# A change to a kernel

A Trainium2 kernel in raw Bass. Each change is traced through the code before it is run; then its result is given, and at the end why.

## The inputs

From the reference program:

~~~python
D_MODEL = 1024
BATCH = 1
SEQ = 512
DEPTH = 2
CHUNK = 64
N_MIXERS = 4
Q_BLOCK = 128
EPS = 1e-6
NEG_INF = -1e30
CONV_WIDTH = 3
MLA_HEADS = 16
MLA_Q_LORA = 256
MLA_KV_LORA = 256
MLA_NOPE = 64
MLA_ROPE = 32
MLA_V = 64
ROPE_THETA = 10000.0
GMLP_BLOCK = 128
GMLP_HALF = 2 * D_MODEL
GMLP_GROUPS = 8
GMLP_GC = GMLP_HALF // GMLP_GROUPS
SWA_WINDOW = 128
WIN_CHUNKS = SWA_WINDOW // CHUNK
WIN_KEYS = WIN_CHUNKS * CHUNK
SWA_Q_HEADS = 16
SWA_KV_HEADS = 4
SWA_GROUP = SWA_Q_HEADS // SWA_KV_HEADS
SWA_HD = 64
REL_BUCKETS = 32
REL_MAX_DIST = 128
FFN_HIDDEN = ((8 * D_MODEL + 3 * 256 - 1) // (3 * 256)) * 256
kernel_name = "hybrid_chunk_causal_interleaved_trunk"
_drawn_inputs = setup_inputs
def setup_inputs(seed: int = 0) -> dict:
    key = jax.random.key(seed)
    ks = iter(jax.random.split(key, 40))
    f32 = jnp.float32
    def w(shape, fan_in):
        return jax.random.normal(next(ks), shape, f32) * fan_in ** -0.5
    def gain(shape):
        return 1.0 + 0.05 * jax.random.normal(next(ks), shape, f32)
    na, nb, ncm, nd = (n_layers_of(m) for m in range(N_MIXERS))
    d = D_MODEL
    return {
        "x": jax.random.normal(next(ks), (BATCH, SEQ, d), f32),
        "norm_mix_g": gain((DEPTH, d)),
        "norm_ffn_g": gain((DEPTH, d)),
        "ffn_w_gate": w((DEPTH, d, FFN_HIDDEN), d),
        "ffn_w_up": w((DEPTH, d, FFN_HIDDEN), d),
        "ffn_w_down": w((DEPTH, FFN_HIDDEN, d), FFN_HIDDEN),
        "final_norm_g": gain((d,)),
        "rel_bias": 0.5 * jax.random.normal(next(ks), (REL_BUCKETS, SWA_Q_HEADS), f32),
        "conv_w_in": w((na, d, 3 * d), d),
        "conv_w": w((na, CONV_WIDTH, d), CONV_WIDTH),
        "conv_w_out": w((na, d, d), d),
        "mla_w_dq": w((nb, d, MLA_Q_LORA), d),
        "mla_q_norm_g": gain((nb, MLA_Q_LORA)),
        "mla_w_uq": w((nb, MLA_Q_LORA, MLA_HEADS * (MLA_NOPE + MLA_ROPE)), MLA_Q_LORA),
        "mla_w_dkv": w((nb, d, MLA_KV_LORA + MLA_ROPE), d),
        "mla_kv_norm_g": gain((nb, MLA_KV_LORA)),
        "mla_w_ukv": w((nb, MLA_KV_LORA, MLA_HEADS * (MLA_NOPE + MLA_V)), MLA_KV_LORA),
        "mla_w_o": w((nb, MLA_HEADS * MLA_V, d), MLA_HEADS * MLA_V),
        "gmlp_w_in": w((ncm, d, 2 * GMLP_HALF), d),
        "gmlp_ln_g": gain((ncm, GMLP_HALF)),
        "gmlp_ln_b": 0.02 * jax.random.normal(next(ks), (ncm, GMLP_HALF), f32),
        "gmlp_w_s": w((ncm, GMLP_GROUPS, GMLP_BLOCK, GMLP_BLOCK), GMLP_BLOCK),
        "gmlp_b_s": gain((ncm, GMLP_GROUPS, GMLP_BLOCK)),
        "gmlp_w_out": w((ncm, GMLP_HALF, d), GMLP_HALF),
        "swa_w_qkv": w((nd, d, (SWA_Q_HEADS + 2 * SWA_KV_HEADS) * SWA_HD), d),
        "swa_sinks": jax.random.normal(next(ks), (nd, SWA_Q_HEADS), f32),
        "swa_w_o": w((nd, SWA_Q_HEADS * SWA_HD, d), SWA_Q_HEADS * SWA_HD),
    }
def setup_inputs(seed=0):
    import zlib
    import numpy as np
    out = dict(_drawn_inputs(seed))
    spreads = {}
    factors = {'mla_q_norm_g': 8.0, 'mla_kv_norm_g': 8.0}
    for name, (base, spread) in spreads.items():
        noise = np.random.default_rng([zlib.crc32(name.encode()), seed]).standard_normal(out[name].shape)
        drawn = base * np.exp(spread * noise) if base else spread * noise
        out[name] = __import__('jax').numpy.asarray(drawn.astype(out[name].dtype))
    for name, factor in factors.items():
        out[name] = (out[name] * factor).astype(out[name].dtype)
    return out
~~~

## The kernel

This version passes the check below. Parts that the changes do not touch are left out, as marked.

~~~python
from contextlib import ExitStack
import concourse.bass as bass
from concourse import mybir
F32 = mybir.dt.float32
F32R = mybir.dt.float32r
ACT = mybir.ActivationFunctionType
ALU = mybir.AluOpType
ds = bass.ds
P = 128
EPS = 1e-6
TILE_BANKS = 4
STAT_BANK = 7
def make_plan(n_hidden):
    shape = {
        "conv_in": (3, 8, [0, 1, 2], 3, [0, 1, 2]),
# ... lines 16 to 22 stand in the diff
        "ffn1": (4, n_hidden // 2, [0, 1, 2, 3], 4, [0, 1, 2, 3]),
        "down1": (8, 4, [0, 1, 2, 3] * 2, 2, [0, 1]),
    }
    plan = {"shape": shape, "unit0": {}, "tile0": {"load": 0}, "home": []}
    slots, prev_unit, nth = [], [], []
    last, count = {}, {}
    banks = [t % TILE_BANKS for t in range(8)]
    for name, (ub, n, unit_slots, tb, tile_banks) in shape.items():
        plan["unit0"][name] = len(slots)
        plan["tile0"][name] = len(banks)
# ... lines 33 to 46 left out
    after, trigger = {}, -1
# ... lines 48 to 50 left out
    plan.update(slots=slots, prev_unit=prev_unit, nth=nth, prev_tile=prev_tile, after=after,
                units=len(slots), tiles=len(banks))
    return plan
def trunk_kernel(nc, w, consts, out):
    x_dram = w["x"].rearrange("b s d -> (b s) d")
    out_dram = out.rearrange("b s d -> (b s) d")
    S, D = x_dram.shape
    F = w["ffn_w_gate"].shape[2]
    DC = D // P
    FC = F // P
    TB = S // P
    HEADS, NOPE, ROPE, VD = 16, 64, 32, 64
    QK = NOPE + ROPE
    HALF = ROPE // 2
    LORA = w["mla_w_dq"].shape[2]
    LC = LORA // P
    SCALE = float(QK) ** -0.5
    PAIRS = HEADS // 2
    PAIR_SRC = 2 * QK
    assert (S, D, DC, TB, LC) == (512, 1024, 8, 4, 2) and FC % 2 == 0
    plan = make_plan(FC)
    U0, T0, shape = plan["unit0"], plan["tile0"], plan["shape"]
# ... lines 73 to 84 left out
    with ExitStack() as ctx:
# ... lines 86 to 89 left out
        def place(name, dims, dt, offset=None):
            size = 4
            for n in dims[1:]:
                size *= n
            size = -(-size // 32) * 32
            if offset is None:
                offset = cursor[0]
                cursor[0] += size
            assert offset + size <= ARENA
            return nc.alloc_sbuf_tensor_at(name, dims, dt, offset=base + offset), offset, offset + size
        xT, _, _ = place("xT", [P, DC, S], F32)
        xg_hi, XG, _ = place("xg_hi", [P, DC, S], F32R)
        xg_lo, _, XG_END = place("xg_lo", [P, DC, S], F32R)
        hid_hi, HID, _ = place("hid_hi", [P, FC, S], F32R)
        hid_lo, HL, HID_END = place("hid_lo", [P, FC, S], F32R)
        wgt_hi, _, _ = place("wgt_hi", [P, 4, 1024], F32R)
        wgt_lo, _, _ = place("wgt_lo", [P, 4, 1024], F32R)
        raw, _, _ = place("raw", [P, 4, 1024], F32)
        inv, _, _ = place("inv", [P, S], F32)
        sq_sum, _, _ = place("sq_sum", [P, S], F32)
        sq, SQ, _ = place("sq", [P, S], F32)
        root, _, _ = place("root", [P, S], F32, SQ)
        ident_t, _, _ = place("ident", [P, P], F32)
        ident = ident_t[:, :]
        ones, _, _ = place("ones", [P, P], F32)
        gain, _, _ = place("gain", [P, G_ROWS], F32)
        small, _, _ = place("small", [P, 64], F32)
        _, TMP, _ = place("tmp_region", [P, 5 * S + 2], F32)
        c_r, _, e = place("c_r", [P, S], F32, TMP)
        x_r, _, e = place("x_r", [P, S], F32, e)
        z, _, e = place("z", [P, S + 2], F32, e)
        cv, _, e = place("cv", [P, S], F32, e)
        y, _, e = place("y", [P, S], F32, e)
        gate_r, _, e = place("gate_r", [P, S], F32, TMP)
        up_r, _, e = place("up_r", [P, S], F32, e)
        act, _, e = place("act", [P, S], F32, e)
        h, _, e = place("h", [P, S], F32, e)
        q_T, _, e = place("q_T", [P, 2, S], F32, TMP)
# ... lines 128 to 133 stand in the diff
        FREE_HI, FREE_LO = HID + (LAT + 2 * LC) * S * 4, HL + (LAT + 2 * LC) * S * 4
        k_T, _, e = place("k_T", [QK, HEADS, S], F32, XG)
        assert e <= XG_END
        v_nat, _, e = place("v_nat", [P, TB, HEADS * VD], F32, FREE_HI)
        v_head, _, e = place("v_head", [P, 2, TB, VD], F32, e)
# ... lines 139 to 144 stand in the diff
        assert e2 <= HID_END
        prob_T, _, e = place("prob_T", [P, 1, L_COLS], F32, e)
        prob_T2, _, e3 = place("prob_T2", [P, 1, L_COLS], F32, cursor[0])
        cursor[0] = e3
        prob_Ts = [prob_T, prob_T2]
        assert e <= HID_END
        o_nat, _, e = place("o_nat", [P, TB, D], F32, XG)
        o_chunk, _, e = place("o_chunk", [P, 2, S], F32, TMP)
        mx, neg_mx, sums, rec = (small[:, 8 * n:8 * n + 8].rearrange("p (b j) -> p b j", b=2) for n in range(4))
        root_c, inv_c = small[:, 32:32 + TB], small[:, 40:40 + TB]
        ps = ctx.enter_context(nc.psum_tensor("ps", [P, 8, 512], F32))
        def sem(name):
            return ctx.enter_context(nc.semaphore(name))
        ident_in, tables_in, gain_in = sem("ident_in"), sem("tables_in"), sem("gain_in")
        x_in = [sem(f"x_in{c}") for c in range(4)]
        raw_in = [sem(f"raw_in{s}") for s in range(4)]
        w_hi, w_lo, w_used = sem("w_hi"), sem("w_lo"), sem("w_used")
        ones_set, z_pad, gain_turned, gain_ready = sem("ones_set"), sem("z_pad"), sem("gain_turned"), sem("gain_ready")
        x_turned = sem("x_turned")
        tile_free = sem("tile_free")
        x_hi, x_lo = sem("x_hi"), sem("x_lo")
        sq_zero, sq_new, sq_added = sem("sq_zero"), sem("sq_new"), sem("sq_added")
        stat_done, root_done, inv_done = sem("stat_done"), sem("root_done"), sem("inv_done")
# ... lines 168 to 174 stand in the diff
        q_prod, q_nope, q_rope, q_step = sem("q_prod"), sem("q_nope"), sem("q_rope"), sem("q_step")
        s_prod, s_read, mx_neg, exp_done = sem("s_prod"), sem("s_read"), sem("mx_neg"), sem("exp_done")
        rec_done, p_ready, p_turned = sem("rec_done"), sem("p_ready"), sem("p_turned")
        pt_dve, pt_act, v_ready, pv_done = sem("pt_dve"), sem("pt_act"), sem("v_ready"), sem("pv_done")
        o_hi, o_lo = sem("o_hi"), sem("o_lo")
        out_scaled, out_turned, out_nat, stored = (sem("out_scaled"), sem("out_turned"),
                                                              sem("out_nat"), sem("stored"))
        out_final = [sem("out_final_even"), sem("out_final_odd")]
        passed = {e.engine: sem(f"passed_{n}") for n, e in (("sp", nc.sync), ("pool", nc.gpsimd), ("dve", nc.vector))}
        def wait(eng, semaphore, value):
            if isinstance(value, int) and value <= 0:
                return
            eng.wait_ge(semaphore, value)
# ... lines 188 to 247 left out
        def unit_hi(eng, name, i, u):
            v, s, prev, nth = unit_numbers(name, i, u)
            _, n, width = source(name, i, u)
            eng.wait_ge(raw_in[s], nth * 16)
            if prev is not None:
                wait(eng, w_used, prev + 1)
            for dst, src in split_parts(name, s, n, width, wgt_hi):
                ins = nc.scalar.activation(dst, src, ACT.Copy)
            ins.then_inc(w_hi, 1)
        def unit_lo(eng, name, i, u):
            v, s, prev, nth = unit_numbers(name, i, u)
            _, n, width = source(name, i, u)
            wait(eng, w_hi, v + 1)
            for (dst, src), (hi, _) in zip(split_parts(name, s, n, width, wgt_lo),
                                           split_parts(name, s, n, width, wgt_hi)):
                ins = nc.vector.tensor_tensor(dst, src, hi.bitcast(F32), ALU.subtract)
            ins.then_inc(w_lo, 1)
        def prepare(eng, make, name, i, u):
            ub, n, slots, _, _ = shape[name]
            if isinstance(i, int):
                for v in plan["after"].get(U0[name] + ub * i + u, []):
                    make(eng, *plan["home"][v])
                return
            ahead = u + len(set(slots))
            make(eng, name, i + ahead // ub, ahead % ub)
# ... lines 273 to 284 left out
        def chunk_products(name, i, u, ks, ready, ready0):
            pe = nc.tensor
            v, s, _, _ = unit_numbers(name, i, u)
            if ks[0] == 0:
                tile_wait(pe, name, i, u)
                wait(pe, w_lo, v + 1)
            hi, lo = (xg_hi, xg_lo) if ready is x_lo else (hid_hi, hid_lo)
            acc = ps[:, shape[name][4][u], :]
            for k in ks:
                if isinstance(i, int) and i == 0 and u == 0:
                    pe.wait_ge(ready, ready0 + k + 1)
                col = slice(k * P, k * P + P)
                ins = product(acc, wgt_hi[:, s, col], wgt_lo[:, s, col], hi[:, k, :], lo[:, k, :],
                              k == 0, k == DC - 1)
            if ks[-1] == DC - 1:
                ins.then_inc(w_used, 1)
        early, late, every = list(range(DC - 1)), [DC - 1], list(range(DC))
# ... lines 302 to 309 left out
        stats = [0]
        def statistic(ready, count):
            pe = nc.tensor
            pe.wait_ge(ready, count)
            if stats[0]:
                pe.wait_ge(root_done, stats[0])
            stats[0] += 1
            nc.tensor.matmul(ps[:, STAT_BANK, :], ones[:, :], sq_sum[:, :], start=True, stop=True).then_inc(stat_done, 1)
        def make_root(eng, n, width):
            eng.wait_ge(stat_done, n + 1)
            if n:
                eng.wait_ge(inv_done, n)
            nc.scalar.activation(root[:, :], ps[:, STAT_BANK, :], ACT.Sqrt, scale=1.0 / width,
                                 bias=small[:, 48:49]).then_inc(root_done, 1)
        def make_inv(eng, n, to=inv):
            eng.wait_ge(root_done, n + 1)
            nc.vector.reciprocal(to[:, :], root[:, :]).then_inc(inv_done, 1)
            eng.wait_ge(inv_done, n + 1)
        block = ctx.enter_context(nc.Block())
        @block.sync
        def _(sp):
            half = D // 4
            sp.dma_start(ident, consts[:, 0:P]).then_inc(ident_in, 16)
            for c in range(0, 4, 2):
                sp.dma_start(x_nat[:, :, c * half:(c + 1) * half],
                             x_dram.rearrange("(t p) d -> p t d", p=P)[:, :, c * half:(c + 1) * half]).then_inc(x_in[c], 16)
# ... lines 336 to 343 left out
            for t in range(TB):
                sp.wait_ge(out_final[t % 2], t // 2 + 1)
                sp.dma_start(out_dram[t * P:(t + 1) * P, :], o_nat[:, t, :]).then_inc(stored, 16)
            sp.wait_ge(stored, 16 * TB)
        def latents(pool):
# ... lines 349 to 368 stand in the diff
            def add_rope(hd, par):
# ... lines 370 to 377 stand in the diff
                for par in range(2):
                    hd = 2 * i + par
                    wait(pool, q_rope, hd + (2 if ahead else 0))
                    v_slice(hd, par)
                    if ahead:
# ... lines 383 to 385 left out
            with pool.Fori(1, PAIRS - 1) as i:
                heads(i)
            pool.wait_ge(q_rope, HEADS)
            heads(PAIRS - 1, ahead=False)
        @block.gpsimd
        def _(pool):
            nc.gpsimd.memset(ones[:, :], 1.0).then_inc(ones_set, 1)
            nc.gpsimd.memset(small[:, :], EPS).then_inc(ones_set, 1)
            nc.gpsimd.memset(z[:, 0:2], 0.0).then_inc(z_pad, 1)
            def clear_sum(n):
                if n:
                    pool.wait_ge(stat_done, stat_of[n])
                nc.gpsimd.memset(sq_sum[:, :], 0.0).then_inc(sq_zero, 1)
            def add_square(n, m, tile):
                wait(pool, tile_free, tile + 1)
                wait(pool, sq_added, m + n * DC)
                nc.gpsimd.tensor_tensor(sq[:, :], xT[:, ds(m, 1), :].rearrange("p a s -> p (a s)"),
                                        xT[:, ds(m, 1), :].rearrange("p a s -> p (a s)"), ALU.mult).then_inc(sq_new, 1)
                wait(pool, sq_new, m + (n * DC + 1))
                pool.wait_ge(sq_zero, n + 1)
                nc.gpsimd.tensor_tensor(sq_sum[:, :], sq_sum[:, :], sq[:, :], ALU.add).then_inc(sq_added, 1)
# ... lines 407 to 417 left out
        def _(sc):
            half = D // 4
# ... lines 420 to 437 left out
            def gain_hi(m, tile, g):
                wait(sc, tile_free, tile + 1)
                nc.scalar.activation(chunk(xg_hi, m), chunk(xT, m), ACT.Copy,
                                     scale=gain[:, ds(m + rows[g], 1)]).then_inc(x_hi, 1)
# ... lines 442 to 445 left out
            def conv_body(i):
# ... lines 447 to 449 left out
                nc.scalar.activation(chunk(hid_hi, i), y[:, :], ACT.Copy).then_inc(y_hi, 1)
# ... lines 451 to 460 left out
            def ffn(l, n_root):
                name = f"ffn{l}"
                make_root(sc, n_root, D)
                def body(i):
                    for t in range(2):
                        n = 2 * i + (t + l * FC)
                        wait(sc, tile_free, i * 4 + (T0[name] + 2 * t + 1))
# ... lines 468 to 471 left out
                        nc.scalar.activation(chunk(hid_hi, 2 * i + t), h[:, :], ACT.Copy).then_inc(h_hi, 1)
# ... lines 473 to 476 left out
            def down0_body(i):
                for u in range(8):
                    if u % 4 == 3:
                        m = u // 4
                        gain_hi(2 * i + m, i * 2 + (T0["down0"] + m), "mix1")
                    prepare(sc, unit_hi, "down0", i, u)
# ... lines 483 to 492 stand in the diff
                    sc.wait_ge(lat_scaled, n + 1)
# ... lines 494 to 503 stand in the diff
                    ins = nc.scalar.activation(k_T[0:NOPE, 2 * n + par, :], ps[64 * par:64 * par + NOPE, n % 4, :], ACT.Copy)
# ... lines 505 to 512 stand in the diff
                k_copy(n)
            def exponentials(hd, par):
                wait(sc, mx_neg, hd + 1)
                for j in range(TB):
                    blk = prob[:, par, L_OFF[j]:L_OFF[j] + (j + 1) * P]
                    ins = nc.scalar.activation(blk, blk, ACT.Exp, bias=neg_mx[:, par, j:j + 1], scale=SCALE,
                                               accum_out=sums[:, par, j:j + 1])
                ins.then_inc(exp_done, 1)
            def turned_copy(hd, par):
                wait(sc, p_turned, 3 * hd + 2)
                wait(sc, pv_done, hd - 1)
                nc.scalar.activation(prob_Ts[par][:, 0, 1024:1280], ps[:, 5, 0:256], ACT.Copy)
                wait(sc, p_turned, 3 * hd + 3)
                nc.scalar.activation(prob_Ts[par][:, 0, 512:1024], ps[:, 4, :], ACT.Copy).then_inc(pt_act, 1)
            def head_out(pair):
                wait(sc, pv_done, 2 * pair + 2)
                nc.scalar.activation(chunk(hid_hi, pair), ps[:, 6, :], ACT.Copy).then_inc(o_hi, 1)
            def q_copy(hd, par):
# ... lines 531 to 536 stand in the diff
                for par in range(2):
                    exponentials(2 * i + par, par)
                    if not (first and par == 0):
# ... lines 540 to 545 stand in the diff
                    unit_hi(sc, "q_up", i + 2, 0)
            attend(0, first=True)
            attend(1)
# ... lines 549 to 556 stand in the diff
            out_body("mla_out", 0, "ffn1")
            out_body("mla_out", 1, "ffn1")
            ffn(1, 5)
            def down1_body(i):
                for u in range(8):
                    if u % 4 == 3:
                        m = 2 * i + u // 4
                        wait(sc, tile_free, i * 2 + (T0["down1"] + u // 4 + 1))
                        wait(sc, out_turned, m - 1)
                        nc.scalar.activation(o_chunk[:, u // 4, :], chunk(xT, m), ACT.Copy,
                                             scale=gain[:, ds(m + rows["final"], 1)]).then_inc(out_scaled, 1)
# ... lines 568 to 572 left out
            sc.wait_ge(stat_done, 7)
            nc.scalar.activation(root_c, ps[:, STAT_BANK, 0:TB], ACT.Sqrt, scale=1.0 / D,
                                 bias=small[:, 48:49]).then_inc(root_done, 1)
            sc.wait_ge(inv_done, 7)
            sc.wait_ge(out_nat, DC)
            for t in range(1, TB, 2):
                nc.scalar.activation(o_nat[:, t, :], o_nat[:, t, :], ACT.Copy, scale=inv_c[:, t:t + 1]).then_inc(out_final[1], 1)
        @block.vector
        def _(ve):
# ... lines 582 to 584 left out
            nc.vector.tensor_copy(gain[:, :], ps[:, 4, 0:G_ROWS]).then_inc(gain_ready, 1)
# ... lines 586 to 645 left out
            def ffn(l, n_inv):
                name = f"ffn{l}"
                make_inv(ve, n_inv)
                def body(i):
                    for t in range(2):
                        n = 2 * i + (t + l * FC)
                        used, tile = i * 4 + (U0[name] + 2 * t), i * 4 + (T0[name] + 2 * t)
                        wait(ve, w_used, used + 1)
                        nc.vector.tensor_tensor(gate_r[:, :], ps[:, 2 * t, :], inv[:, :], ALU.mult).then_inc(tile_free, 1)
                        prepare(ve, unit_lo, name, i, 2 * t)
                        wait(ve, w_used, used + 2)
                        nc.vector.tensor_tensor(up_r[:, :], ps[:, 2 * t + 1, :], inv[:, :], ALU.mult).then_inc(tile_free, 1)
                        wait(ve, tile_free, tile + 2)
                        wait(ve, act_done, n + 1)
                        nc.vector.tensor_tensor(h[:, :], act[:, :], up_r[:, :], ALU.mult).then_inc(h_new, 1)
# ... lines 661 to 668 left out
            def down0_body(i):
                for u in range(8):
                    if u % 4 == 3:
                        t = u // 4
                        m = 2 * i + t
                        residual(m, t, i * 8 + (U0["down0"] + u + 1))
                        wait(ve, tile_free, i * 2 + (T0["down0"] + t + 1))
                        gain_lo(m, m + 2 * DC, "mix1")
                    prepare(ve, unit_lo, "down0", i, u)
            with ve.Fori(0, 3) as i:
# ... lines 679 to 709 stand in the diff
                    nc.vector.scalar_tensor_tensor(hid_lo[:, LAT + n, :], c_[:, c, :],
# ... lines 711 to 725 stand in the diff
                prepare(ve, unit_lo, "kv_up", 0, u)
            def rope_q(hd, par):
                wait(ve, q_prod, hd + 1)
# ... lines 729 to 740 stand in the diff
                    W = (j + 1) * P
                    if n < 3:
                        wait_apart(ve, s_prod, 3 * hd + (n + 1))
                    bank, col = {3: (0, 0), 1: (2, 0), 2: (1, 0), 0: (1, 384)}[j]
                    ins = nc.vector.tensor_tensor_reduce(
                        prob[:, par, L_OFF[j]:L_OFF[j] + W], ps[:, bank, col:col + W], mask[:, S - W:S],
                        1.0, -3.0e38, ALU.add, ALU.max, mx[:, par, j:j + 1])
                    if n != 2:
                        ins.then_inc(s_read, 1)
                wait(ve, s_read, 3 * hd + 3)
                nc.vector.tensor_scalar(neg_mx[:, par, :], mx[:, par, :], -SCALE, None, ALU.mult).then_inc(mx_neg, 1)
            def turned_copy(hd, par):
                wait(ve, p_turned, 3 * hd + 1)
                wait(ve, pv_done, hd - 1)
                nc.vector.tensor_copy(prob_Ts[par][:, 0, 0:512], ps[:, 3, :]).then_inc(pt_dve, 1)
            def normalise(hd, par):
                wait(ve, exp_done, hd + 1)
                wait(ve, p_ready, hd - 1)
                nc.vector.reciprocal(rec[:, par, :], sums[:, par, :]).then_inc(rec_done, 1)
                wait(ve, rec_done, hd + 1)
                for j in range(TB):
                    blk = prob[:, par, L_OFF[j]:L_OFF[j] + (j + 1) * P]
                    ins = nc.vector.tensor_scalar(blk, blk, rec[:, par, j:j + 1], None, ALU.mult)
                ins.then_inc(p_ready, 1)
            def head_out(pair):
                wait(ve, o_hi, pair + 1)
                nc.vector.tensor_tensor(chunk(hid_lo, pair), ps[:, 6, :], chunk(hid_hi, pair).bitcast(F32),
# ... lines 768 to 790 stand in the diff
            out_body("mla_out", 0, "ffn1", 3)
            out_body("mla_out", 1, "ffn1", 3)
            ffn(1, 5)
            def copy_out(m, bank):
                wait(ve, out_turned, m + 1)
                nc.vector.tensor_copy(o_nat[:, :, ds(m * P, P)],
                                      ps[:, bank, :].rearrange("p (t f) -> p t f", t=TB)).then_inc(out_nat, 1)
# ... lines 798 to 811 left out
            ve.wait_ge(root_done, 7)
            nc.vector.reciprocal(inv_c, root_c).then_inc(inv_done, 1)
            ve.wait_ge(inv_done, 7)
            ve.wait_ge(out_nat, DC)
            for t in range(0, TB, 2):
                nc.vector.tensor_scalar(o_nat[:, t, :], o_nat[:, t, :], inv_c[:, t:t + 1], None, ALU.mult).then_inc(out_final[0], 1)
        @block.tensor
        def _(pe):
            pe.wait_ge(ident_in, 16)
            for m in range(DC):
# ... lines 822 to 829 left out
                for t in range(TB):
                    ins = nc.tensor.transpose(ps[:, m % TILE_BANKS, t * P:(t + 1) * P],
# ... lines 832 to 842 left out
            def down_tile(name, i, t, turn=None):
                l = int(name[-1])
                for q in range(4):
# ... lines 846 to 851 left out
                    for k in range(n):
# ... lines 853 to 856 left out
                        col = slice(k * P, k * P + P)
                        ins = product(ps[:, t, :], wgt_hi[:, s, col], wgt_lo[:, s, col], hid_hi[:, c, :],
                                      hid_lo[:, c, :], c == 0, c == FC - 1)
                    ins.then_inc(w_used, 1)
                    if q == 1 and turn is not None:
                        turn()
            for k in every:
                chunk_products("conv_in", 0, 0, [k], x_lo, 0)
                chunk_products("conv_in", 0, 1, [k], x_lo, 0)
            chunk_products("conv_in", 0, 2, early[:4], x_lo, 0)
            statistic(sq_added, DC)
            chunk_products("conv_in", 0, 2, every[4:], x_lo, 0)
            later_bodies("conv_in", x_lo, 0)
            wide_phase("conv_out", y_lo, 0)
            wide_phase("ffn0", x_lo, DC, stat=2 * DC)
            for t in range(2):
                down_tile("down0", 0, t)
# ... lines 874 to 884 stand in the diff
            q_slot = shape["q_up"][2][0]
            def q_product(hd, par, pair):
                wait(pe, q_nope, hd)
                wait(pe, q_rope, hd)
                if par == 0:
                    wait(pe, w_lo, pair + (U0["q_up"] + 1))
                for c in range(LC):
                    col = slice((2 * c + par) * P, (2 * c + par + 1) * P)
                    ins = product(ps[:, 7, :], wgt_hi[:, q_slot, col], wgt_lo[:, q_slot, col], lat(hid_hi, LC + c),
                                  lat(hid_lo, LC + c), c == 0, c == LC - 1)
                return ins
            def q_pair(pair, par):
                hd = 2 * pair + par
                ins = q_product(hd, par, pair)
                ins.then_inc(q_prod, 1)
# ... lines 900 to 905 stand in the diff
                slot = plan["slots"][units[0]]
# ... lines 907 to 913 stand in the diff
                    for c in range(LC):
                        if n_k == 0:
                            pe.wait_ge(lat_lo, c + 1)
                        col = (2 * c + pair % 2) * P
                        wh, wl = (part[:, s, col:col + P] for part in (wgt_hi, wgt_lo))
# ... lines 919 to 933 stand in the diff
                        acc = ps[:, 4 + n_v % 3, :].rearrange("p (s n) -> p s n", s=2)
                        nc.tensor.matmul(acc, lat(hid_hi, c)[:, tok], vh, start=c == 0, stop=False)
                        nc.tensor.matmul(acc, lat(hid_hi, c)[:, tok], vl, start=False, stop=False)
                        ins = nc.tensor.matmul(acc, lat(hid_lo, c)[:, tok], vh, start=False, stop=c == LC - 1)
                    ins.then_inc(v_prod, 1)
                    n_v += 1
                    if half == 1 and b == 1:
                        q_pair(0, 1)
# ... lines 942 to 962 stand in the diff
                    if n == 0:
                        wait(pe, pt_dve, hd)
                    if n == 1:
                        wait(pe, pt_act, hd)
                    for b in bs:
                        bank, col = {0: (3, 0), 2: (5, 0), 1: (4, 0), 3: (4, 384)}[b]
                        for j in range(b, TB):
                            ins = nc.tensor.transpose(ps[:, bank, col + (j - b) * P:col + (j - b + 1) * P],
                                                      prob[:, par, L_OFF[j] + b * P:L_OFF[j] + (b + 1) * P], ident)
                    ins.then_inc(p_turned, 1)
            def weigh(hd, par, pair):
# ... lines 974 to 977 left out
                    wait(pe, o_lo, pair)
                for b in range(TB):
                    n = (TB - b) * P
                    ins = nc.tensor.matmul(ps[VD * par:VD * par + VD, 6, b * P:S], v_head[:, par, b, :],
                                           prob_Ts[par][:, 0, PT_OFF[b]:PT_OFF[b] + n], start=b == 0, stop=b == TB - 1)
# ... lines 983 to 990 stand in the diff
                    if ahead:
                        q_pair(i + 1, par)
                if ahead:
                    q_used(i + 1)
            attend(0, first=True)
            attend(1)
            with pe.Fori(2, PAIRS - 1) as i:
                attend(i)
            attend(PAIRS - 1, ahead=False)
            pe.wait_ge(s_read, 3 * HEADS)
            chunk_products("mla_out", 0, 0, every[:6], o_lo, 0)
# ... lines 1002 to 1010 left out
            pe.wait_ge(pt_dve, HEADS)
# ... lines 1012 to 1014 left out
            def turn_out(m, buf):
                wait(pe, out_scaled, m + 1)
                wait(pe, out_nat, m)
                for t in range(TB):
                    ins = nc.tensor.transpose(ps[:, 4 + buf, t * P:(t + 1) * P], o_chunk[:, buf, t * P:(t + 1) * P], ident)
                ins.then_inc(out_turned, 1)
# ... lines 1021 to 1028 left out
            for t in range(TB):
                ins = nc.tensor.matmul(ps[:, STAT_BANK, t:t + 1], sq_sum[:, t * P:(t + 1) * P], ones[:, 0:1],
# ... lines 1031 to 1035 left out
def shape_constants(seq, rope_dim, theta=10000.0):
# ... lines 1037 to 1040 left out
    inv = (np.float32(theta) ** (-np.arange(0, rope_dim, 2, dtype=np.float32) / np.float32(rope_dim))).astype(np.float32)
    ang = inv[:, None] * np.arange(seq, dtype=np.float32)[None, :]
    cos, sin = np.cos(ang), np.sin(ang)
    rope = np.zeros((P, seq), np.float32)
# ... lines 1045 to 1065 left out
~~~

## The check

Each version is built for the chip and then run in the instruction-level simulator with its race detector on. The run must end, and the outputs must be finite and agree with the reference within bounds. A version can fail by a data race, a semaphore race, a deadlock, NaN or inf, wrong values, a read of memory that it has not written, or a refusal by the build. The simulator fills memory that was never written with NaN and refuses most reads of bytes that still belong to an earlier tile.

## Change 1, to the kernel above

~~~diff
--- before.py
+++ after.py
@@ -16,7 +16,7 @@
         "conv_out": (4, 2, [0, 1, 2, 3], 4, [0, 1, 2, 3]),
         "ffn0": (4, n_hidden // 2, [0, 1, 2, 3], 4, [0, 1, 2, 3]),
         "down0": (8, 4, [0, 1, 2, 3] * 2, 2, [0, 1]),
-        "latent": (5, 1, [0, 1, 2, 3, 0], 5, [0, 1, 2, 3, 0]),
+        "latent": (5, 1, [0, 1, 2, 3, 0], 5, [0, 1, 2, 3, 4]),
         "kv_up": (4, 1, [2, 3, 0, 1], 0, []),
         "q_up": (1, 8, [2], 0, []),
         "mla_out": (4, 2, [0, 1, 2, 3], 4, [0, 1, 2, 3]),
@@ -128,6 +128,7 @@
         rope_s, _, e = place("rope_s", [P, S], F32, e)
         k_rope, _, e = place("k_rope", [P, S], F32, e)
         inv_lat, _, e = place("inv_lat", [P, S], F32, e)
+        lat_square, _, _ = place("lat_square", [P, LC, S], F32, TMP)
         x_nat, _, _ = place("x_nat", [P, TB, D], F32, HID)
         gain_rows, _, _ = place("gain_rows", [P, P], F32, HL)
         LAT = DC
@@ -139,6 +140,7 @@
         mask, _, e = place("mask", [P, S], F32, e)
         assert e <= HL
         prob, _, e = place("prob", [P, 2, L_COLS], F32, FREE_LO)
+        lat_ms, _, _ = place("lat_ms", [P, S], F32, FREE_LO)
         c_kv, _, e2 = place("c_kv", [P, LC, S], F32, e)
         c_q, _, e2 = place("c_q", [P, LC, S], F32, e2)
         rope, _, e2 = place("rope", [P, S], F32, e2)
@@ -168,7 +170,7 @@
         conv_step, y_new, y_hi, y_lo = sem("conv_step"), sem("y_new"), sem("y_hi"), sem("y_lo")
         act_done, h_new, h_hi, h_lo = sem("act_done"), sem("h_new"), sem("h_hi"), sem("h_lo")
         rope_step, k_rope_done = sem("rope_step"), sem("k_rope_done")
-        lat_sq, lat_sum, lat_scaled = sem("lat_sq"), sem("lat_sum"), sem("lat_scaled")
+        lat_sq, ms_done, inv_both, lat_scaled = sem("lat_sq"), sem("ms_done"), sem("inv_both"), sem("lat_scaled")
         lat_hi, lat_lo = sem("lat_hi"), sem("lat_lo")
         k_prod, k_out, v_prod, v_out = sem("k_prod"), sem("k_out"), sem("v_prod"), sem("v_out")
         k_rope_set = sem("k_rope_set")
@@ -349,20 +351,6 @@
             pool.wait_ge(w_used, U0["latent"])
             pool.dma_start(mask[:, :], consts[:, P:P + S]).then_inc(tables_in, 16)
             pool.dma_start(rope[:, :], consts[:, P + S:P + 2 * S]).then_inc(tables_in, 16)
-            for k, c in enumerate((c_kv, c_q)):
-                pool.wait_ge(tile_free, T0["latent"] + (LC if k == 0 else LC + 1 + LC))
-                pool.wait_ge(stat_done, 3 + k)
-                pool.wait_ge(inv_done, 3 + k)
-                nc.gpsimd.tensor_tensor(sq_sum[:, :], c[:, 0, :], c[:, 0, :], ALU.mult).then_inc(lat_sq, 1)
-                nc.gpsimd.tensor_tensor(sq[:, :], c[:, 1, :], c[:, 1, :], ALU.mult).then_inc(lat_sq, 1)
-                pool.wait_ge(lat_sq, 2 * k + 2)
-                nc.gpsimd.tensor_tensor(sq_sum[:, :], sq_sum[:, :], sq[:, :], ALU.add).then_inc(lat_sum, 1)
-            pool.wait_ge(k_rope_done, 1)
-            pool.wait_ge(lat_sum, 2)
-            pool.wait_ge(w_used, U0["latent"] + 5)
-            for hd in range(HEADS):
-                ins = nc.gpsimd.tensor_copy(k_T[NOPE:QK, hd, :], k_rope[NOPE:QK, :])
-            ins.then_inc(k_rope_set, 1)
             def v_slice(hd, par):
                 wait(pool, pv_done, hd - 1)
                 nc.gpsimd.tensor_copy(v_head[:, par, :, :], v_nat[:, :, ds(hd * VD, VD)]).then_inc(v_ready, 1)
@@ -370,8 +358,9 @@
                 wait(pool, q_step, 2 * hd + 2)
                 nc.gpsimd.tensor_tensor(q_T[NOPE:QK, par, :], q_T[NOPE:QK, par, :], rope_s[NOPE:QK, :],
                                         ALU.add).then_inc(q_rope, 1)
-            pool.wait_ge(k_rope_set, 1)
             for par in range(2):
+                if par:
+                    pool.wait_ge(q_rope, 1)
                 add_rope(par, par)
             pool.wait_ge(v_out, 2 * TB)
             def heads(i, ahead=True):
@@ -483,10 +472,17 @@
             with sc.Fori(0, 3) as i:
                 down0_body(i)
             down0_body(3)
-            prepare(sc, unit_hi, "latent", 0, 0)
-            prepare(sc, unit_hi, "latent", 0, 1)
-            make_root(sc, 2, D)
-            prepare(sc, unit_hi, "latent", 0, 2)
+            def square(k, c):
+                sc.wait_ge(w_used, U0["latent"] + (LC + 1) * k + c + 1)
+                if k:
+                    sc.wait_ge(stat_done, 4)
+                nc.scalar.activation(lat_square[:, c, :], ps[:, (LC + 1) * k + c, :], ACT.Square).then_inc(lat_sq, 1)
+            def latent_root(k):
+                n = 3 + k
+                sc.wait_ge(ms_done, 2 * k + 2)
+                sc.wait_ge(inv_done, n)
+                nc.scalar.activation(root[:, :], lat_ms[:, :], ACT.Sqrt, scale=1.0 / LORA,
+                                     bias=small[:, 48:49]).then_inc(root_done, 1)
             def latent_hi(k, g):
                 for c in range(LC):
                     n = LC * k + c
@@ -494,10 +490,23 @@
                     src = (c_kv, c_q)[k][:, c, :]
                     nc.scalar.activation(hid_hi[:, LAT + n, :], src, ACT.Copy,
                                          scale=gain[:, rows[g] + c:rows[g] + c + 1]).then_inc(lat_hi, 1)
-            make_root(sc, 3, LORA)
+            make_root(sc, 2, D)
+            for c in range(LC):
+                square(0, c)
+                prepare(sc, unit_hi, "latent", 0, c)
+            latent_root(0)
+            prepare(sc, unit_hi, "latent", 0, 2)
             latent_hi(0, "kv_norm")
+            square(1, 0)
             prepare(sc, unit_hi, "latent", 0, 3)
+            square(1, 1)
             prepare(sc, unit_hi, "latent", 0, 4)
+            def k_rope_part(n):
+                if n == 0:
+                    sc.wait_ge(k_rope_done, 1)
+                nc.scalar.activation(k_T[NOPE:QK, 4 * n:4 * n + 4, :],
+                                     k_rope[NOPE:QK, :].unsqueeze(1).broadcast_to([ROPE, 4, S]),
+                                     ACT.Copy).then_inc(k_rope_set, 1)
             def k_copy(n):
                 sc.wait_ge(k_prod, n + 1)
                 for par in range(2):
@@ -505,8 +514,11 @@
                 ins.then_inc(k_out, 1)
             for n in range(4):
                 k_copy(n)
-            make_root(sc, 4, LORA)
+                if n == 0:
+                    latent_root(1)
+            k_rope_part(0)
             latent_hi(1, "q_norm")
+            k_rope_part(1)
             for u in range(4):
                 prepare(sc, unit_hi, "kv_up", 0, u)
             for n in range(4, PAIRS):
@@ -531,6 +543,8 @@
                 wait(sc, q_prod, hd + 1)
                 nc.scalar.activation(q_T[0:NOPE, par, :], ps[0:NOPE, 7, :], ACT.Copy).then_inc(q_nope, 1)
             q_copy(0, 0)
+            k_rope_part(2)
+            k_rope_part(3)
             q_copy(1, 1)
             prepare(sc, unit_hi, "q_up", 0, 0)
             def attend(i, first=False, ahead=True, prep=True):
@@ -540,6 +554,8 @@
                         turned_copy(2 * i + (par - 1), 1 - par)
                     if ahead:
                         q_copy(2 * i + (2 + par), par)
+                    if isinstance(i, int) and i >= PAIRS - 2:
+                        unit_hi(sc, "mla_out", 0, 2 * (i - PAIRS + 2) + par)
                 if not first:
                     head_out(i - 1)
                 if prep:
@@ -549,8 +565,6 @@
             with sc.Fori(2, PAIRS - 2) as i:
                 attend(i)
             attend(PAIRS - 2, prep=False)
-            for v in range(U0["mla_out"], U0["mla_out"] + 4):
-                unit_hi(sc, *plan["home"][v])
             attend(PAIRS - 1, ahead=False, prep=False)
             turned_copy(HEADS - 1, 1)
             head_out(PAIRS - 1)
@@ -679,31 +693,18 @@
                 down0_body(i)
             down0_body(3)
             L0, B0 = U0["latent"], T0["latent"]
-            make_inv(ve, 2)
-            for c in range(LC):
-                ve.wait_ge(w_used, L0 + c + 1)
-                nc.vector.tensor_tensor(c_kv[:, c, :], ps[:, c, :], inv[:, :], ALU.mult).then_inc(tile_free, 1)
-                prepare(ve, unit_lo, "latent", 0, c)
-            ve.wait_ge(w_used, L0 + LC + 1)
-            ve.wait_ge(tables_in, 32)
-            nc.vector.tensor_tensor(k_rope[NOPE:QK, :], ps[NOPE:QK, 2, :], rope[NOPE:QK, :], ALU.mult).then_inc(rope_step, 1)
-            nc.vector.tensor_tensor(rope_s[NOPE:QK, :], ps[QK:P, 2, :], rope[QK:P, :], ALU.mult).then_inc(tile_free, 1)
-            ve.wait_ge(rope_step, 1)
-            ve.wait_ge(tile_free, B0 + LC + 1)
-            nc.vector.tensor_tensor(k_rope[NOPE:QK, :], k_rope[NOPE:QK, :], rope_s[NOPE:QK, :], ALU.add).then_inc(rope_step, 1)
-            ve.wait_ge(rope_step, 2)
-            nc.vector.tensor_tensor(k_rope[NOPE:QK, :], k_rope[NOPE:QK, :], inv[NOPE:QK, :], ALU.mult).then_inc(k_rope_done, 1)
-            prepare(ve, unit_lo, "latent", 0, LC)
+            def mean_square(k):
+                ve.wait_ge(stat_done, 4 + k)
+                if k:
+                    ve.wait_ge(root_done, 4)
+                nc.vector.tensor_tensor(lat_ms[:, :], ps[:, STAT_BANK, :], inv[:, :], ALU.mult).then_inc(ms_done, 1)
+                ve.wait_ge(ms_done, 2 * k + 1)
+                nc.vector.tensor_tensor(lat_ms[:, :], lat_ms[:, :], inv[:, :], ALU.mult).then_inc(ms_done, 1)
             def c_q_out(c):
                 ve.wait_ge(w_used, L0 + LC + 2 + c)
-                nc.vector.tensor_tensor(c_q[:, c, :], ps[:, (3, 0)[c], :], inv[:, :], ALU.mult).then_inc(tile_free, 1)
-            def latent_lo(k, n_inv, g):
-                make_inv(ve, n_inv, inv_lat)
+                nc.vector.tensor_tensor(c_q[:, c, :], ps[:, LC + 1 + c, :], inv[:, :], ALU.mult).then_inc(tile_free, 1)
+            def latent_lo(k, g):
                 c_ = (c_kv, c_q)[k]
-                for c in range(LC):
-                    nc.vector.tensor_tensor(c_[:, c, :], c_[:, c, :], inv_lat[:, :], ALU.mult).then_inc(lat_scaled, 1)
-                if k == 0:
-                    c_q_out(0)
                 for c in range(LC):
                     n = LC * k + c
                     ve.wait_ge(lat_hi, n + 1)
@@ -711,15 +712,39 @@
                                                    gain[:, rows[g] + c:rows[g] + c + 1],
                                                    hid_hi[:, LAT + n, :].bitcast(F32), ALU.mult,
                                                    ALU.subtract).then_inc(lat_lo, 1)
-            latent_lo(0, 3, "kv_norm")
+            make_inv(ve, 2)
+            for c in range(LC):
+                prepare(ve, unit_lo, "latent", 0, c)
+            mean_square(0)
+            make_inv(ve, 3, inv_lat)
+            nc.vector.tensor_tensor(inv_lat[:, :], inv_lat[:, :], inv[:, :], ALU.mult).then_inc(inv_both, 1)
+            ve.wait_ge(inv_both, 1)
+            for c in range(LC):
+                nc.vector.tensor_tensor(c_kv[:, c, :], ps[:, c, :], inv_lat[:, :], ALU.mult).then_inc(lat_scaled, 1)
+            ve.wait_ge(w_used, L0 + LC + 1)
+            ve.wait_ge(tables_in, 32)
+            nc.vector.tensor_tensor(k_rope[NOPE:QK, :], ps[NOPE:QK, 2, :], rope[NOPE:QK, :], ALU.mult).then_inc(rope_step, 1)
+            nc.vector.tensor_tensor(rope_s[NOPE:QK, :], ps[QK:P, 2, :], rope[QK:P, :], ALU.mult).then_inc(tile_free, LC + 1)
+            latent_lo(0, "kv_norm")
+            prepare(ve, unit_lo, "latent", 0, LC)
+            c_q_out(0)
             prepare(ve, unit_lo, "latent", 0, LC + 1)
+            ve.wait_ge(rope_step, 1)
+            ve.wait_ge(tile_free, B0 + LC + 1)
+            nc.vector.tensor_tensor(k_rope[NOPE:QK, :], k_rope[NOPE:QK, :], rope_s[NOPE:QK, :], ALU.add).then_inc(rope_step, 1)
+            ve.wait_ge(rope_step, 2)
+            nc.vector.tensor_tensor(k_rope[NOPE:QK, :], k_rope[NOPE:QK, :], inv[NOPE:QK, :], ALU.mult).then_inc(k_rope_done, 1)
             c_q_out(1)
             prepare(ve, unit_lo, "latent", 0, LC + 2)
+            mean_square(1)
+            make_inv(ve, 4, inv_lat)
+            for c in range(LC):
+                nc.vector.tensor_tensor(c_q[:, c, :], c_q[:, c, :], inv_lat[:, :], ALU.mult).then_inc(lat_scaled, 1)
+            latent_lo(1, "q_norm")
             def v_copy(n):
                 ve.wait_ge(v_prod, n + 1)
                 nc.vector.tensor_copy(v_nat[:, n % TB, (n // TB) * 512:(n // TB + 1) * 512],
                                       ps[:, 4 + n % 3, :]).then_inc(v_out, 1)
-            latent_lo(1, 4, "q_norm")
             for n in range(TB):
                 v_copy(n)
             for u in range(4):
@@ -729,12 +754,6 @@
                 wait(ve, q_rope, hd)
                 nc.vector.tensor_tensor(rope_s[NOPE:QK, :], ps[QK:P, 7, :], rope[QK:P, :], ALU.mult).then_inc(q_step, 1)
                 nc.vector.tensor_tensor(q_T[NOPE:QK, par, :], ps[NOPE:QK, 7, :], rope[NOPE:QK, :], ALU.mult).then_inc(q_step, 1)
-            rope_q(0, 0)
-            for n in range(TB, 2 * TB):
-                v_copy(n)
-                if n == TB + 1:
-                    rope_q(1, 1)
-            prepare(ve, unit_lo, "q_up", 0, 0)
             def row_max(hd, par):
                 wait(ve, p_turned, 3 * (hd - 2) + 3)
                 for n, j in enumerate((3, 1, 2, 0)):
@@ -768,23 +787,30 @@
                                         ALU.subtract).then_inc(o_lo, 1)
             def attend(i, first=False, ahead=True, prep=True):
                 for par in range(2):
-                    row_max(2 * i + par, par)
                     if not (first and par == 0):
+                        row_max(2 * i + par, par)
                         turned_copy(2 * i + (par - 1), 1 - par)
-                    normalise(2 * i + par, par)
                     if ahead:
                         rope_q(2 * i + (2 + par), par)
+                    normalise(2 * i + par, par)
+                    if isinstance(i, int) and i >= PAIRS - 2:
+                        unit_lo(ve, "mla_out", 0, 2 * (i - PAIRS + 2) + par)
                 if not first:
                     head_out(i - 1)
                 if prep:
                     unit_lo(ve, "q_up", i + 2, 0)
+            rope_q(0, 0)
+            for n in range(TB, 2 * TB):
+                v_copy(n)
+                if n == TB + 1:
+                    rope_q(1, 1)
+                    row_max(0, 0)
+            prepare(ve, unit_lo, "q_up", 0, 0)
             attend(0, first=True)
             attend(1)
             with ve.Fori(2, PAIRS - 2) as i:
                 attend(i)
             attend(PAIRS - 2, prep=False)
-            for v in range(U0["mla_out"], U0["mla_out"] + 4):
-                unit_lo(ve, *plan["home"][v])
             attend(PAIRS - 1, ahead=False, prep=False)
             turned_copy(HEADS - 1, 1)
             head_out(PAIRS - 1)
@@ -874,11 +900,20 @@
             with pe.Fori(1, 4) as i:
                 for t in range(2):
                     down_tile("down0", i, t)
+            def latent_statistic(k):
+                pe.wait_ge(lat_sq, LC * (k + 1))
+                pe.wait_ge(root_done, 3)
+                if k:
+                    pe.wait_ge(ms_done, 2)
+                stats[0] += 1
+                for c in range(LC):
+                    ins = nc.tensor.matmul(ps[:, STAT_BANK, :], ones[:, :], lat_square[:, c, :], start=c == 0,
+                                           stop=c == LC - 1)
+                ins.then_inc(stat_done, 1)
             first_two("latent", x_lo, 2 * DC, 3 * DC)
             chunk_products("latent", 0, 2, every, x_lo, 2 * DC)
-            chunk_products("latent", 0, 3, every[:3], x_lo, 2 * DC)
-            statistic(lat_sum, 1)
-            chunk_products("latent", 0, 3, every[3:], x_lo, 2 * DC)
+            latent_statistic(0)
+            chunk_products("latent", 0, 3, every, x_lo, 2 * DC)
             chunk_products("latent", 0, 4, every, x_lo, 2 * DC)
             def lat(part, n):
                 return part[:, LAT + n, :]
@@ -900,6 +935,18 @@
             def q_used(pair):
                 wait(pe, q_prod, 2 * pair + 2)
                 pe.sem_inc(w_used, 1)
+            def logits(hd, par):
+                wait(pe, q_nope, hd + 1)
+                wait(pe, q_rope, hd + 1)
+                for n, js in enumerate(((3,), (1,), (2, 0))):
+                    wait(pe, s_read, 3 * (hd - 1) + (n + 1))
+                    for j in js:
+                        W = (j + 1) * P
+                        bank, col = {3: (0, 0), 1: (2, 0), 2: (1, 0), 0: (1, 384)}[j]
+                        ins = nc.tensor.matmul(ps[:, bank, col:col + W], q_T[0:QK, par, j * P:(j + 1) * P],
+                                               k_T[0:QK, ds(hd, 1), 0:W].rearrange("p a w -> p (a w)"),
+                                               start=True, stop=True)
+                    ins.then_inc(s_prod, 1)
             n_k, n_v = 0, 0
             for half in range(2):
                 units = [U0["kv_up"] + 2 * half + n for n in range(2)]
@@ -907,7 +954,8 @@
                 pe.wait_ge(w_lo, units[1] + 1)
                 for pair in range(4):
                     if n_k < 4:
-                        pe.wait_ge(tile_free, plan["tile0"]["mla_out"])
+                        pe.wait_ge(tile_free, T0["latent"] + 4)
+                        pe.wait_ge(lat_sq, LC + 1)
                     else:
                         pe.wait_ge(k_out, n_k - 3)
                     s = slot + pair // 2
@@ -919,15 +967,23 @@
                         ins = product(ps[:, n_k % 4, :], wh, wl, lat(hid_hi, c), lat(hid_lo, c), c == 0, c == LC - 1)
                     ins.then_inc(k_prod, 1)
                     n_k += 1
-                if half == 0:
-                    statistic(lat_sum, 2)
-                else:
+                    if n_k == 1:
+                        latent_statistic(1)
+                if half == 1:
                     pe.wait_ge(lat_lo, 2 * LC)
-                    pe.wait_ge(root_done, 5)
+                    pe.wait_ge(ms_done, 4)
                     q_pair(0, 0)
                 for b in range(TB):
+                    if half == 1 and b == 2:
+                        q_used(0)
+                        pe.wait_ge(k_out, PAIRS)
+                        pe.wait_ge(k_rope_set, 4)
+                        logits(0, 0)
                     if n_v >= 3:
                         pe.wait_ge(v_out, n_v - 2)
+                    if n_v == 0:
+                        pe.wait_ge(tile_free, T0["latent"] + 5)
+                        pe.wait_ge(lat_sq, 2 * LC)
                     tok = slice(b * P, (b + 1) * P)
                     for c in range(LC):
                         vh, vl = (part[:, slot:slot + 2, 512 + c * 256:768 + c * 256] for part in (wgt_hi, wgt_lo))
@@ -942,21 +998,6 @@
                 pe.wait_ge(v_prod, n_v)
                 pe.wait_ge(k_prod, n_k)
                 pe.sem_inc(w_used, 2)
-            q_used(0)
-            pe.wait_ge(k_out, PAIRS)
-            pe.wait_ge(k_rope_set, 1)
-            def logits(hd, par):
-                wait(pe, q_nope, hd + 1)
-                wait(pe, q_rope, hd + 1)
-                for n, js in enumerate(((3,), (1,), (2, 0))):
-                    wait(pe, s_read, 3 * (hd - 1) + (n + 1))
-                    for j in js:
-                        W = (j + 1) * P
-                        bank, col = {3: (0, 0), 1: (2, 0), 2: (1, 0), 0: (1, 384)}[j]
-                        ins = nc.tensor.matmul(ps[:, bank, col:col + W], q_T[0:QK, par, j * P:(j + 1) * P],
-                                               k_T[0:QK, ds(hd, 1), 0:W].rearrange("p a w -> p (a w)"),
-                                               start=True, stop=True)
-                    ins.then_inc(s_prod, 1)
             def turn(hd, par):
                 wait(pe, p_ready, hd + 1)
                 for n, bs in enumerate(((0,), (2,), (1, 3))):
@@ -983,8 +1024,8 @@
                 ins.then_inc(pv_done, 1)
             def attend(i, first=False, ahead=True):
                 for par in range(2):
-                    logits(2 * i + par, par)
                     if not (first and par == 0):
+                        logits(2 * i + par, par)
                         turn(2 * i + (par - 1), 1 - par)
                     if not first:
                         weigh(2 * i + (par - 2), par, i - 1)
~~~

### Trace

1. Hunks in order.
- Plan: fifth "latent" tile moves from bank 0 to bank 4.
- `lat_square` [P,2,S] at TMP, 4096 bytes, the bytes of `q_T`; `lat_ms` at FREE_LO, the first 2048 bytes of `prob`.
- Semaphores: `lat_sum` removed; `ms_done`, `inv_both` added.
- Pool: the square, add and `k_T` rope copies go; `wait_ge(q_rope, 1)` is added before the second `add_rope`.
- Scalar: `square`, `latent_root`, `k_rope_part` added; `unit_hi` of "mla_out" moves into `attend` 6 and 7.
- Vector: `mean_square`, a new scaling order, `row_max(0, 0)` moved early, `rope_q` before `normalise`, `unit_lo` of "mla_out" moved.
- Tensor: `latent_statistic`, new waits before the K and V products, `logits(0, 0)` moved to half 1, b=2.

2. Counts. `stat_done`: 3 after the statistic of `first_two`, 4 and 5 after the latent statistics. `mean_square` waits 4 and 5. `root_done`: 3 after `make_root(2)`, 4 and 5 after `latent_root`; `make_inv(3)` and `make_inv(4)` wait 4 and 5. `ms_done` runs 1 to 4; `latent_root` waits 2 and 4. `tile_free` gains 3+1+1 = 5, as before. `k_rope_set` reaches 4. `stats[0]` still rises twice. All totals agree.

3. `lat_square` against earlier users of TMP (`gate_r`, `up_r`). `square(0,0)` waits `w_used` L0+1, after all down0 products, which needed every `h`; `h` was written after `act` and `up_r` were read. Closed. `square(1,c)` waits `stat_done` 4, so statistic 0 has read it. Later `q_T` writes wait `q_prod` 1, a matmul after statistic 1; the Trainium skill, "PSUM — Partial Sum Buffer", states that matmuls complete in program order. Closed.

4. Scalar and vector readers of one PSUM bank; the same page counts read against read as a collision.
- Banks 0, 1: `square(0,c)` precedes `stat_done` 4, which `mean_square(0)` waits for before the `c_kv` reads. Ordered.
- Bank 2: vector only.
- Bank 3: `square(1,0)` waits `w_used` L0+4 and `stat_done` 4. `c_q_out(0)` waits `w_used` L0+LC+2+0 = L0+4. Does anything else order them? Vector order: `latent_lo(0)`, `prepare(latent,2)`, `c_q_out(0)`. Scalar order: `prepare(latent,2)`, `latent_hi(0)`, `square(1,0)`, `prepare(latent,3)`. The last scalar events that the vector queue waits for are `lat_hi` 2 and the `w_hi` of `prepare(latent,2)`, and both stand before `square(1,0)`. `square(1,0)` waits for nothing from the vector queue later than `lat_scaled` 2. The activation starts right after `latent_hi(0)`; `c_q_out(0)` starts after two `scalar_tensor_tensor` and whatever `prepare(latent,2)` emits. Nothing orders the two reads of `ps[:, 3, :]`, all four quadrants.
- Bank 4: `square(1,1)` waits L0+5, and so does `c_q_out(1)`. The vector queue passes `prepare(latent,3)` first, whose `w_hi` comes from the scalar `prepare(latent,3)`, before `square(1,1)`. `lat_sq` is never waited for by the vector engine. Again two engines read one bank unordered, both released by the same `w_used` value L0+5 if they arrive early.
In the old code the pool squared SBUF copies, and these banks had one reader. This is a new bank conflict.

5. Tensor writes after those reads. K products into banks 0 to 3 wait `tile_free` T0+4 and `lat_sq` 3. T0+4 comes from `c_q_out(0)`, later on the vector queue than the reads of banks 0 to 2; the `c_kv` reads are also covered by `lat_lo`. `lat_sq` 3 covers `square(1,0)`. V products into bank 4 wait T0+5 and `lat_sq` 4. Closed. The first write of bank 4 by latent unit 4 depends on `tile_wait` and the plan lines, which are left out.

6. STAT_BANK 7. Statistic 0 waits `root_done` 3, the read by `make_root(2)`. Statistic 1 waits `ms_done` 2. `q_pair(0,0)` waits `ms_done` 4. Each group starts with `start=c == 0`. Closed.

7. `lat_ms` and `root`. `mean_square(1)` waits `root_done` 4 before overwriting. `latent_root(k)` waits `inv_done` 3+k before writing `root`. `inv_lat` is rewritten by `make_inv(4)` after `lat_lo` consumers and waits on `lat_hi` 2, which imply `lat_scaled` 2. `prob` is first written by `row_max(0,0)`, after `make_inv(4)` waited `root_done` 5. FREE_LO is 12 chunks into `hid_lo`; down0 has finished before `stat_done` 4. `root` shares bytes with `sq`, last read before `sq_added` 24, which precedes `stat_done` 3. Closed.

8. `c_q` scaled in place. `c_q_out(1)` increments `tile_free` to B0+5; the vector queue does not wait for it directly. Between lie waits on `stat_done` 5, `ms_done` 3 and `inv_done` 5, completions of later vector instructions. The hardware queue is FIFO, so this is a weak suspicion only.

9. Arithmetic. Sum of raw squares times `inv` twice equals the sum of squares of the scaled latent; `c_kv` = raw × `inv_lat` × `inv`. `c_q` already carries `inv` and gets the plain `inv_lat`. Correct. fp32 matmul operands match the existing `statistic`.

10. `k_T` aliases `xg`. `k_rope_part(0)` follows `square(1,1)`, which waited L0+5, the last reader of `xg`. It waits `k_rope_done`. `rope_s` rewrite by `rope_q(0,0)` follows `rope_step` 2. Start partition 64, 32 partitions, broadcast source in a later dim: legal in form.

11. Deadlock, latent phase. Unit 4's weights are prepared after unit 0 if `after` maps that way (slot 0 reused); those lines are left out. Scalar `square(0,1)` needs unit 1, prepared earlier. Statistic 0 needs `lat_sq` 2, available. The kv_up units 2,3,0,1 follow latent units 2,3,4 by slot; the first four K products need the first two, made at `prepare(latent,2)` and `(latent,3)`, neither behind a K product. Statistic 1 needs `lat_sq` 4; `latent_root(1)` follows `k_copy(0)`; vector `mean_square(1)` precedes `v_copy`. No cycle in the printed lines.

12. Early `logits(0,0)`. It needs `q_used(0)`, `k_out` 8, `k_rope_set` 4, `q_rope` 1. The pool's `add_rope(0)` needs `q_step` 2 from `rope_q(0,0)`. Scalar `k_rope_part(2,3)` follow `q_copy(0,0)`. `row_max(0,0)` stands after `v_copy(5)`; product n_v=6 needs `v_out` 4 and comes after logits. No cycle. `pe.sem_inc(w_used, 1)` for q_up unit 0 now precedes the `+2` for kv_up half 1: the count passes U0["q_up"]−1 before half 1's V products finish. Scalar's next `w_used` wait, for q_up unit 1, asks U0["q_up"]+1, reached only after both. "mla_out" units come far later. Closed on printed lines.

13. "mla_out" in `attend`: u = 0,1,2,3 at (6,0),(6,1),(7,0),(7,1). Slot 2 is written at (7,0), waiting on `w_used` of q_up unit 7, given by `q_used(7)` at the end of the tensor `attend(6)`. That needs `q_copy(14,0)`, done in scalar `attend(6)`. Closed.

14. Weighing. The earliest fault is step 4: unordered scalar and vector reads of banks 3 and 4, present on every schedule as a missing order. The remaining doubt is whether the detector flags read against read. The forecast is a PSUM bank conflict at `square(1,0)` against `c_q_out(0)`.

Verdict before the run: it fails with a data race (chance of passing: 30 in 100).

### Result

The version failed with a data race.

~~~text
PsumBankConflict: PSUM bank conflict (core 0): DVE READ(ps) and the earlier Activation READ(ps) both use PSUM bank 3, partitions 0-31, and nothing orders them: the earlier instruction is Activation instruction #210 and engine DVE is only synchronized with Activation instructions through #209.
Prior Instruction I-1135 : ACT Activation wait:S[stat_done]>=4 out=[dt.float32@lat_square_79_set:[[1024, 128], [1, 512]]] in=[dt.float32@ps_set+1536:[[4096, 128], [1, 512]], 0, 1, 0] func=ActivationFunctionType.Square  update:S[lat_sq]++1
Current Instruction I-2213 : DVE TensorTensor wait:S[w_used]>=112 out=[dt.float32@c_q_89_set:[[1024, 128], [1, 512]]] in=[dt.float32@ps_set+1536:[[4096, 128], [1, 512]], dt.float32@inv_57_set:[[512, 128], [1, 512]]] op=AluOpType.mult  update:S[tile_free]++1
~~~

## Trying a fix

Step 4 found this: ACT #210, I-1135, is `square(1, 0)` after `stat_done` 4; DVE's I-2213 is `c_q_out(0)` after `w_used` 112; both read bank 3. Step 4's bank 4 pair has the same slip. Each vector read needs its square's completion, `lat_sq` 3 or 4: `LC + c + 1`.

~~~diff
--- before.py
+++ after.py
@@ -703,4 +703,5 @@
             def c_q_out(c):
                 ve.wait_ge(w_used, L0 + LC + 2 + c)
+                ve.wait_ge(lat_sq, LC + c + 1)
                 nc.vector.tensor_tensor(c_q[:, c, :], ps[:, LC + 1 + c, :], inv[:, :], ALU.mult).then_inc(tile_free, 1)
             def latent_lo(k, g):
~~~

`lat_sq` rises only on the scalar queue, in the order (0,0), (0,1), (1,0), (1,1), so 3 and 4 name exactly the squares of banks 3 and 4. Neither square waits for `c_q_out` or anything after it, so the printed lines show no new cycle. No space is added. The remaining risk is a second fault behind the first, in the early `row_max(0, 0)`, the regrouped `w_used` counts or the left-out plan lines. Chance of passing: 82 in 100.

The patched version passed the check.

The pass confirms that the `lat_sq` order removes the bank 3 report and shows no second fault behind it; bank 4 was mended by the same line but not tested alone, and the patched version was not run on a chip. The patch cures the fault. It gives up only the freedom of `c_q_out` to run before its square. The `w_used` wait kept there is now implied, since `square(1, c)` waits for the same value.

## Why change 1 failed

The rule comes from the Trainium skill, "PSUM — Partial Sum Buffer": two engines may not access one bank and quadrant at once, reads included. In the earlier kernel the squares were taken from SBUF copies, and only the vector engine read these tiles. On a chip an overlap raises `PSUM_COLLISION` and mostly returns wrong data to the readers (not run).

The trace in hindsight. Step 4 decided it. The result settles the doubt of step 14: the detector flags read against read. The bank 4 pair of step 4 was not reported; the patched version orders it with `lat_sq` 4.

Step 12 rests on left-out lines where it closes the wait of q_up unit 1. The four kv_up units precede q_up, so the count is U0["q_up"]−2 after half 0, −1 after `q_used(0)` and +1 after the final `+2`. The quoted value holds, but the wait depends on the lines that compute `prev` and `after`, which are left out. Steps 5 and 11 also rest on left-out lines, and say so. Step 11 names the "kv_up" slots 2, 3, 0, 1 as if they were unit numbers, and leaves out one predecessor: the latent units that used these slots before are 2, 3, 4 and 1.

Step 8 is false in counting `stat_done` 5 among the completions of later vector instructions: the last matmul of `latent_statistic(1)` raises it, and only `ms_done` 3 and `inv_done` 5 come from the vector engine. The pass shows only that the simulator does not flag the pair of step 8.

To carry over. When a change makes a second engine read a matmul result straight from PSUM, in the same bank and quadrant as the first engine's read, check that a chain of waits orders the two reads, most directly by one reader waiting on a semaphore raised by the other's read. A shared wait on the producer's semaphore orders neither reader against the other, and two reads of one bank and quadrant can collide.
